# A change to a kernel

A Trainium2 kernel in Tile. Each change is traced through the code before it is run; then its result is given, and at the end why.

## The inputs

From the reference program:

~~~python
D_MODEL = 1024
BATCH = 1
SEQ = 1024
DEPTH = 2
DEC_BATCH = 1
DEC_SEQ = 32
PAST_LEN = 256
CHUNK = 64
N_MIXERS = 2
N_RET_LAYERS = (DEPTH + 1) // 2
N_GLA_LAYERS = DEPTH // 2
RET_HEADS = 4
RET_DK = D_MODEL // RET_HEADS
RET_DV = 2 * D_MODEL // RET_HEADS
RET_QK = RET_HEADS * RET_DK
RET_V = RET_HEADS * RET_DV
ROPE_BASE = 10000.0
GLA_HEADS = 4
GLA_DK = D_MODEL // 2 // GLA_HEADS
GLA_DV = D_MODEL // GLA_HEADS
GLA_QK = GLA_HEADS * GLA_DK
GLA_V = GLA_HEADS * GLA_DV
GLA_GATE_RANK = 16
GLA_TAU = 16.0
D_FF = 2816
CONV_W = 3
EPS = 1e-6
kernel_name = "hybrid_retention_gla_convffn_step"
_drawn_inputs = setup_inputs
def setup_inputs(seed: int = 0) -> dict:
    key = jax.random.key(seed)
    ks = jax.random.split(key, 24)
    nrm = lambda k, shape, s: jax.random.normal(k, shape, dtype=jnp.float32) * s
    D = D_MODEL
    return {
        "x_prompt": nrm(ks[0], (BATCH, SEQ, D), 1.0),
        "x_sample": nrm(ks[1], (DEC_BATCH, DEC_SEQ, D), 1.0),
        "state_ret": nrm(ks[2], (N_RET_LAYERS, DEC_BATCH, RET_HEADS, RET_DK, RET_DV), 0.5),
        "state_gla": nrm(ks[3], (N_GLA_LAYERS, DEC_BATCH, GLA_HEADS, GLA_DK, GLA_DV), 0.5),
        "cache_conv": nrm(ks[4], (DEPTH, DEC_BATCH, CONV_W - 1, 2 * D_FF), 1.0),
        "norm_mix": 1.0 + nrm(ks[5], (DEPTH, D), 0.02),
        "norm_ffn": 1.0 + nrm(ks[6], (DEPTH, D), 0.02),
        "norm_final": 1.0 + nrm(ks[7], (D,), 0.02),
        "ret_w_in": nrm(ks[8], (N_RET_LAYERS, D, 2 * RET_QK + 2 * RET_V), D ** -0.5),
        "ret_gn_g": 1.0 + nrm(ks[9], (N_RET_LAYERS, RET_HEADS, RET_DV), 0.02),
        "ret_w_out": nrm(ks[10], (N_RET_LAYERS, RET_V, D), RET_V ** -0.5),
        "gla_w_in": nrm(ks[11], (N_GLA_LAYERS, D, 2 * GLA_QK + 2 * GLA_V + GLA_GATE_RANK), D ** -0.5),
        "gla_w_a2": nrm(ks[12], (N_GLA_LAYERS, GLA_GATE_RANK, GLA_QK), GLA_GATE_RANK ** -0.5),
        "gla_b_a": nrm(ks[13], (N_GLA_LAYERS, GLA_QK), 0.01),
        "gla_norm_g": 1.0 + nrm(ks[14], (N_GLA_LAYERS, GLA_HEADS, GLA_DV), 0.02),
        "gla_w_out": nrm(ks[15], (N_GLA_LAYERS, GLA_V, D), GLA_V ** -0.5),
        "ffn_w_up": nrm(ks[16], (DEPTH, D, 2 * D_FF), D ** -0.5),
        "ffn_conv_w": nrm(ks[17], (DEPTH, CONV_W, 2 * D_FF), CONV_W ** -0.5),
        "ffn_conv_b": nrm(ks[18], (DEPTH, 2 * D_FF), 0.01),
        "ffn_w_down": nrm(ks[19], (DEPTH, D_FF, D), D_FF ** -0.5),
    }
def setup_inputs(seed=0):
    import zlib
    import numpy as np
    out = dict(_drawn_inputs(seed))
    spreads = {}
    factors = {'norm_final': 2.859,
     'ret_gn_g': 3.52,
     'gla_b_a': 8.0,
     'gla_norm_g': 6.459,
     'ffn_conv_b': 5.482}
    for name, (base, spread) in spreads.items():
        noise = np.random.default_rng([zlib.crc32(name.encode()), seed]).standard_normal(out[name].shape)
        drawn = base * np.exp(spread * noise) if base else spread * noise
        out[name] = __import__('jax').numpy.asarray(drawn.astype(out[name].dtype))
    for name, factor in factors.items():
        out[name] = (out[name] * factor).astype(out[name].dtype)
    return out
~~~

## The kernel

This version passes the check below. Parts that the changes do not touch are left out, as marked.

~~~python
from contextlib import ExitStack
import numpy as np
import concourse.bass as bass
import concourse.tile as tile
from concourse import mybir
from concourse._compat import with_exitstack
F32 = mybir.dt.float32
F32R = mybir.dt.float32r
U32 = mybir.dt.uint32
AF = mybir.ActivationFunctionType
ALU = mybir.AluOpType
PSUM = bass.MemoryType.PSUM
# ... lines 13 to 16 left out
TS = 32
T = TP + TS
PAST = 256
CH = [(0, 352), (352, 352), (704, 352)]
TH = 264
CQ = [(c * TH, TH) for c in range(4)]
CM = [(0, 384), (384, 384), (768, 288)]
RH, RDK, RDV = 4, 256, 512
GH, GDK, GDV = 4, 128, 256
NF = 22
# ... lines 27 to 32 left out
def minors(c):
    c0, n = CM[c]
# ... lines 35 to 42 left out
def trunk_kernel(ctx: ExitStack, tc: tile.TileContext, io):
    nc = tc.nc
    V, S, G, PE = nc.vector, nc.scalar, nc.gpsimd, nc.tensor
# ... lines 46 to 61 left out
    xh, xl = [XA[:, j * KT * T:(j + 1) * KT * T].rearrange("p (k t) -> p k t", k=KT) for j in range(2)]
    R = bp.tile([P, T], F32, tag="R", name="R")
    rc = bp.tile([P, 12], F32, tag="rc", name="rc")
    gcol = const("gcol", [P, 5, KT])
    ones = cp.tile([P, P], F32, tag="ones", name="ones")
    V.memset(ones, 1.0)
    epsc = cp.tile([P, 1], F32, tag="epsc", name="epsc")
    V.memset(epsc, EPS)
    cnt = [0]
    def uid():
        cnt[0] += 1
        return cnt[0]
    def raw_tile(name):
        return wp.tile([P, D], F32, tag="raw", name=name, bufs=3)
    def w_tile(name):
        return wp.tile([P, D], F32R, tag="w", name=name, bufs=10)
    def load_w(src, dst=None, after=None, queue=nc.sync, raw=None):
        i = uid()
        behind = None
        if raw is None:
            raw = raw_tile(f"raw{i}")
        else:
            raw, behind = raw
        load = queue.dma_start(raw, src)
        if behind is not None:
            order(load, behind)
        hi, lo = dst or (w_tile(f"whi{i}"), w_tile(f"wlo{i}"))
        ins = S.copy(hi, raw), V.tensor_tensor(lo, raw, hi.bitcast(F32), op=ALU.subtract)
        if after is not None:
            for a, b in zip(ins, after):
                if b is not None:
                    order(a, b)
        return hi, lo
    ahead, x_end, split_last, puts, turn_after = {}, [None], [None], [], []
    snap_after = [None]
    puts_after, wsl_last, behind, x_cast, split_cast = [None], [None], {}, [None], [None]
    def preload(*keys):
        for k in keys:
            ahead[k] = load_w(io[k[0]][k[1:]])
    def weights(*key, after=None):
        return ahead.pop(key) if key in ahead else load_w(io[key[0]][key[1:]], None, after)
    def proj(ps, w, c0, n):
        hi, lo = w
        for kt in range(KT):
            k = slice(kt * P, kt * P + P)
            rh = xh[:, kt, c0:c0 + n]
            PE.matmul(ps, hi[:, k], rh, start=kt == 0, stop=False)
            PE.matmul(ps, hi[:, k], xl[:, kt, c0:c0 + n], start=False, stop=False)
            mm = PE.matmul(ps, lo[:, k], rh, start=False, stop=kt == KT - 1)
        return mm
    sqb = [2]
    def sumsq(ss, kt, src, n, on_dve=False):
        def square(dst):
            if on_dve:
                V.tensor_tensor(dst, src, src, op=ALU.mult)
            else:
                S.activation(dst, src, AF.Square)
        s_ = ss[kt % len(ss)]
        if kt < len(ss):
            square(s_[:, :n])
            if n < 384:
                G.memset(s_[:, n:], 1.0)
        else:
            sq = nps[0].tile([P, 384], F32, tag="sq", name=f"sq{uid()}", bufs=sqb[0])
            square(sq[:, :n])
            eng = V if kt % 2 == 0 else G
            eng.tensor_tensor(s_[:, :n], s_[:, :n], sq[:, :n], op=ALU.add)
    def split_x(idx, src, kt, c0, n):
        g = gcol[:, idx, kt:kt + 1]
        ins = S.activation(xh[:, kt, c0:c0 + n], src, AF.Copy, scale=g)
        V.scalar_tensor_tensor(xl[:, kt, c0:c0 + n], src, g, xh[:, kt, c0:c0 + n].bitcast(F32),
                               op0=ALU.mult, op1=ALU.subtract)
        return ins
    last_r = [None]
    def rsqrt(r_, t_, m_):
        if table[0] is None:
            S.activation(t_, m_, AF.Sqrt)
            V.reciprocal(r_, t_)
        else:
            order(S.activation(t_, m_, AF.Ln), table[0])
            last_r[0] = S.activation(r_, t_, AF.Exp, scale=-0.5)
            order(last_r[0], table[0])
        V.tensor_tensor(t_, r_, r_, op=ALU.mult)
        V.scalar_tensor_tensor(t_, t_, -0.5, m_, op0=ALU.mult, op1=ALU.mult)
        return V.scalar_tensor_tensor(r_, t_, 1.5, r_, op0=ALU.add, op1=ALU.mult)
    def rms_a(ss, c, ps, again=False, after=None):
        i = uid()
        if again and c == 2:
            for s_ in ss:
                G.tensor_copy(s_[:, 288:384].rearrange("p (j t) -> p j t", j=3),
                              s_[:, 256:288].unsqueeze(1).to_broadcast([P, 3, TS]))
        for m in range(3):
            for s_ in ss:
                mm = PE.matmul(ps[:, m:m + 1], s_[:, m * P:m * P + P], ones[:, 0:1],
                               start=s_ is ss[0], stop=s_ is ss[-1])
                if after is not None:
                    order(mm, after)
        tm = nps[0].tile([P, 2, 3], F32, tag="tm", name=f"tm{i}", bufs=2)
        m_, t_ = tm[:, 0], tm[:, 1]
        r_ = rc[:, 3 * c:3 * c + 3]
        V.tensor_scalar(m_, ps[:, 0:3], 1.0 / D, EPS, op0=ALU.mult, op1=ALU.add)
        rsqrt(r_, t_, m_)
        dg = nps[0].tile([P, 3, P], F32, tag="dg", name=f"dg{i}", bufs=1)
        V.tensor_tensor(dg, ident.unsqueeze(1).to_broadcast([P, 3, P]),
                        r_.unsqueeze(2).to_broadcast([P, 3, P]), op=ALU.mult)
        return dg
    def rms_b(dg, c, ps, copy=True):
        c0, n = CM[c]
        mm = PE.matmul(ps[:, :n], ones, dg.rearrange("p m t -> p (m t)")[:, :n], start=True, stop=True)
        if copy:
            S.copy(R[:, c0:c0 + n], ps[:, :n])
        return mm
    table, last_silu = [None], [None]
    def silu(a):
        last_silu[0] = S.activation(a, a, AF.Silu)
        return last_silu[0]
    def ln_exp_table(after):
        table[0] = S.preload_act_table_set("natural_log_exp_and_others")
        if after is not None:
            order(table[0], after)
    joined, row_end = [], []
    def rms_row(ss, c0, n, ps, after=None, join=False):
        i = uid()
        if join:
            joined[:] = [G.tensor_tensor(ss[0][:, :n], ss[0][:, :n], ss[1][:, :n], op=ALU.add)]
            ss = ss[:1]
        ps = ps[:, :n]
        for j, s_ in enumerate(ss):
            mm = PE.matmul(ps, ones, s_[:, :n], start=j == 0, stop=j == len(ss) - 1)
            if not join:
                joined[:] = [mm]
            if after is not None:
                order(mm, after)
        m_ = nps[0].tile([P, 384], F32, tag="dg", name=f"rm{i}", bufs=1)[:, :n]
        t_ = nps[0].tile([P, 384], F32, tag="sq", name=f"rt{i}", bufs=2)[:, :n]
        r_ = R[:, c0:c0 + n]
        if table[0] is None:
            ins = V.tensor_scalar(m_, ps, 1.0 / D, EPS, op0=ALU.mult, op1=ALU.add)
            rsqrt(r_, t_, m_)
            return ins
        order(S.activation(t_, ps, AF.Ln, scale=1.0 / D, bias=epsc), table[0])
        last_r[0] = S.activation(r_, t_, AF.Exp, scale=-0.5)
        order(last_r[0], table[0])
        squared = S.activation(t_, r_, AF.Square)
        order(squared, table[0])
        ins = V.tensor_scalar(m_, ps, 1.0 / D, EPS, op0=ALU.mult, op1=ALU.add)
        V.scalar_tensor_tensor(t_, t_, -0.5, m_, op0=ALU.mult, op1=ALU.mult)
        row_end[:] = [V.scalar_tensor_tensor(r_, t_, 1.5, r_, op0=ALU.add, op1=ALU.mult), squared]
        return ins
    def new_ss(depth=1):
        return [nps[0].tile([P, 384], F32, tag="ss", name=f"ss{uid()}", bufs=2 * depth) for _ in range(2)]
    def sample_x(pl):
        xs = pl.tile([P, KT, P], F32R, tag="xs", name=f"xs{uid()}")
        for j in range(4):
            S.copy(xs[:, :, j * TS:j * TS + TS], (xh if j < 3 else xl)[:, :, TP:T].bitcast(F32))
        return xs
    def value_rows(ps, w, t0, xs, x):
        for kt in range(KT):
# ... lines 220 to 226 left out
            if kt:
                PE.matmul(ps[:3 * TS], xs[:, kt, 0:3 * TS], lo, start=False, stop=False)
            PE.matmul(ps, xs[:, kt], hi, start=kt == 0, stop=kt == KT - 1)
            if kt == 0:
                PE.matmul(ps[:3 * TS], xs[:, kt, 0:3 * TS], lo, start=False, stop=False)
    def stack_left(dst, src, scale):
        a, b, c, d = [dst[j:j + TS] for j in range(0, P, TS)]
# ... lines 234 to 237 left out
    def stack_v(dst, ps, r_):
        l = slice(2 * TS, 3 * TS)
# ... lines 240 to 250 left out
    def x_sums(X, x1, x2, plain=True, spare=None):
        lo, hi = slice(0, 4), slice(4, 8)
        b11, b21, b12, b22 = x1[:, lo], x1[:, hi], x2 and x2[:, lo], x2 and x2[:, hi]
        def split(o, v):
            def run():
                x_cast[0] = S.copy(X[o][:, 0], v)
                return V.tensor_tensor(X[o][:, 1], v, X[o][:, 0].bitcast(F32), op=ALU.subtract)
# ... lines 258 to 269 left out
    def seven(X, wsrc, sm, snap_room, begin, put, first):
# ... lines 271 to 343 left out
        def product(f, s, i, after):
# ... lines 345 to 352 left out
            if bank not in d:
                d[bank] = sm("pu")
            ps = d[bank][:, :TH]
            wh, wl = W[f][m]
            x = X[s][m]
# ... lines 358 to 387 left out
    scr_x = io["scr_x"]
# ... lines 389 to 413 left out
    def retention():
        es = ExitStack()
        qkp = es.enter_context(pool("qkp"))
        XP = XA.rearrange("p (c f j k t) -> p c f j k t", c=4, f=2, j=2, k=4)
# ... lines 418 to 452 left out
        def value_weights(h, after=(None, None)):
# ... lines 454 to 458 left out
        for h in range(RH):
# ... lines 460 to 462 left out
            qs = rp.tile([P, 2, 2, TS], F32, tag="qs", name=f"qs{uid()}", bufs=2)
            def before(m):
                i = uid()
                t0 = m * P
                L = P if m < 8 else TS
# ... lines 468 to 533 left out
                if m == 2 and h == 0:
                    for j in range(4):
                        for f in range(2):
                            S.copy(xs[:, 4 * f:4 * f + 4, j * TS:j * TS + TS].rearrange("p k (c t) -> p k c t", c=4),
# ... lines 538 to 540 left out
            def output(ctx):
# ... lines 542 to 582 left out
                def norm(sm, after=None, i=i, on=on, L=L, t0=t0, h=h, sg=sg, kept=kept):
                    pt = sm(f"pt{i}").rearrange("p (e t) -> p e t", e=4)
# ... lines 585 to 647 left out
    def ret_in(XP, qk_tile, cs, decays):
# ... lines 649 to 655 left out
        def sm(name):
            return pp.tile([P, 512], F32, tag="ps", name=f"{name}{uid()}", bufs=8)
# ... lines 658 to 661 left out
        X = [{1: XP[:, 2 * s, 0], 2: XP[:, 2 * s, 1], 5: XP[:, 2 * s + 1, 0], 3: XP[:, 2 * s + 1, 1]}
             for s in range(2)]
        def more(s, tile_):
            X[s].update(zip((6, 7, 4), [tile_[:, o * 8 * TH:(o + 1) * 8 * TH].rearrange(
# ... lines 666 to 705 left out
        def row(c, xms, after, behind=None):
# ... lines 707 to 709 left out
            for j in range(n):
                src, L = (xm[c][:, j + 2 - n], P) if n == 2 or j else (xms[:TS], TS)
# ... lines 712 to 717 left out
            ps = sm("pn")
            for j, (o, k, L, i0) in enumerate(((0, at, P, 0), (P, at + 1, P, 0), (2 * P, 0, TS, 8 * c))):
# ... lines 720 to 726 left out
        def parts(c, after=None):
# ... lines 728 to 731 left out
        def plain(j, c, ds=(0, 1), after=None):
            for d in ds:
                ps = sm("pj")[:, :TH]
# ... lines 735 to 746 left out
                elif c == 3:
                    last.append(lambda j=j, d=d, ps=ps: S.copy(qk0[c][:, j, d], ps))
# ... lines 749 to 751 left out
        held, last = [], []
# ... lines 753 to 759 left out
        def sums(s):
            x1, x2 = xr[2 * s], xr[2 * s + 1]
            a, b = x_sums(X[s], x1, x2, False)
# ... lines 763 to 796 left out
        weight_sums, product, weight_steps = seven(X, wsrc, sm, lambda: room("sn"), begin, put, {})
        V.memset(rr, 1.0)
        xms = w_tile("xms").bitcast(F32)
        warm = sm("pw")
# ... lines 801 to 808 left out
        nc.sync.dma_start(xms[:TS], io["xM_s"])
# ... lines 810 to 818 left out
        plain(1, 0, after=mm)
# ... lines 820 to 825 left out
        before = end[0]
# ... lines 827 to 836 left out
        plain(1, 2, after=mm)
# ... lines 838 to 844 left out
        for f in last:
# ... lines 846 to 886 left out
    def gla(closers):
# ... lines 888 to 894 left out
        def groups_of(c):
            return [(0, 3, P)] if c < 2 else [(0, 2, P), (2, 3, TS)]
        def qk_products(h, c):
            c0, n = CM[c]
# ... lines 899 to 906 left out
        def qk_out(c, ps):
            c0, n = CM[c]
# ... lines 909 to 914 left out
        def gate(h, c):
            c0, n = CM[c]
# ... lines 917 to 922 left out
            t2 = t384(g1, "t2", bufs=1)
            V.tensor_scalar(t2[:, :n], pz[:, :n], ba[:, h:h + 1], 0.0, op0=ALU.add, op1=ALU.min)
            expln(t1[:, :n], t1[:, :n], AF.Exp, scale=-1.0)
            expln(t1[:, :n], t1[:, :n], AF.Ln, bias=1.0)
            V.tensor_tensor(t2[:, :n], t2[:, :n], t1[:, :n], op=ALU.subtract)
            b = t384(g1, "b")
            V.tensor_tensor_scan(b[:, :n], smask[:, :n], t2[:, :n], 0.0, op0=ALU.mult, op1=ALU.add)
            return b
        def project(h, c):
            if (h, c) == (0, 1):
                qk = qk_out(c, qk_products(h, c))
                return gate(h, c), *qk
            b = gate(h, c)
            return b, *qk_out(c, qk_products(h, c))
        def weigh(h, c, bqk):
            b, q, k = bqk
            c0, n = CM[c]
            X = {}
            for s in LEVELS:
                ncol = n if s <= 16 else n // 128 * 128
                bv = b[:, :ncol].rearrange("p (m s) -> p m s", s=2 * s)
                nblk = ncol // (2 * s)
                x = t384(g1, f"x{s}")
                dv = xv = x[:, :ncol].rearrange("p (m s) -> p m s", s=2 * s)
                G.tensor_tensor(dv, bv, bv[:, :, s - 1:s].to_broadcast([P, nblk, 2 * s]), op=ALU.subtract)
                expln(dv[:, :, :s], dv[:, :, :s], AF.Exp, scale=-1.0 / TAU)
                expln(dv[:, :, s:], dv[:, :, s:], AF.Exp, scale=1.0 / TAU)
                kq = k[:, :ncol].rearrange("p (m s) -> p m s", s=2 * s)
                qq = q[:, :ncol].rearrange("p (m s) -> p m s", s=2 * s)
                for ins in (V.tensor_tensor(xv[:, :, :s], dv[:, :, :s], kq[:, :, :s], op=ALU.mult),
                            V.tensor_tensor(xv[:, :, s:], dv[:, :, s:], qq[:, :, s:], op=ALU.mult)):
                    if masked[0] is not None:
                        order(ins, masked[0])
                    elif s <= 16:
                        order(ins, features[2])
                X[s] = x
            e = t384(g1, "e", bufs=1)
            expln(e[:, :n], b[:, :n], AF.Exp, scale=1.0 / TAU)
            ins = V.tensor_tensor(e[:, :n], e[:, :n], q[:, :n], op=ALU.mult)
            order(ins, features[2] if masked[0] is None else masked[0])
            qh = t384(g2, "qh", F32R, 2)
            ql = t384(g2, "ql", F32R, 2)
            S.copy(qh[:, :n], e[:, :n])
            ins = V.tensor_tensor(ql[:, :n], e[:, :n], qh[:, :n].bitcast(F32), op=ALU.subtract)
            if masked[0] is not None:
                order(ins, masked[0])
            eL = g2.tile([P, 3], F32, tag="eL", name=f"eL{uid()}", bufs=2)
            kd = t384(g1, "kd", bufs=1)
            for mi, (o, t0, L) in enumerate(minors(c)):
                G.tensor_tensor(kd[:, o:o + L], b[:, o:o + L],
                                b[:, o + L - 1:o + L].to_broadcast([P, L]), op=ALU.subtract)
                expln(eL[:, mi:mi + 1], b[:, o + L - 1:o + L], AF.Exp, scale=1.0 / TAU)
            expln(kd[:, :n], kd[:, :n], AF.Exp, scale=-1.0 / TAU)
            V.tensor_tensor(kd[:, :n], kd[:, :n], k[:, :n], op=ALU.mult)
            return q, k, X, qh, ql, kd, eL
        def scores(h, c, w):
            q, k, X, qh, ql, kd, eL = w
            mins = minors(c)
            groups = groups_of(c)
            pa = pp.tile([P, 3, P], F32, tag="lv", name=f"pa{uid()}", bufs=2)
            for mi, (o, t0, L) in enumerate(mins):
                for a in range(0, L, TS):
                    PE.matmul(pa[a:a + TS, mi, :L], k[:, o + a:o + a + TS], q[:, o:o + L], start=True, stop=True)
                for s in (64, 32, 16):
                    for a in range(0, L, 2 * s):
                        if a + 2 * s > L:
                            continue
                        for b in range(a, a + s, TS):
                            e = min(b + TS, a + s)
                            PE.matmul(pa[b:e, mi, a + s:a + 2 * s], X[s][:, o + b:o + e],
                                      X[s][:, o + a + s:o + a + 2 * s], start=True, stop=True)
            A = t384(g1, "A", bufs=1)
            Av = A.rearrange("p (m i) -> p m i", i=P)
            for m0, m1, L in groups:
                first_mask[0] = masked[0] = V.tensor_tensor(Av[:L, m0:m1, :L], pa[:L, m0:m1, :L],
                                            dmask[:L, :L].unsqueeze(1).to_broadcast([L, m1 - m0, L]), op=ALU.mult)
            for l0 in range(0, len(LOW), 2):
                pl = pp.tile([P, 2, 3, P // 2], F32, tag="lv", name=f"pl{uid()}", bufs=2)
                two = [(li, LOW[li], pl[:, li - l0]) for li in (l0, l0 + 1)]
# ... lines 1002 to 1009 stand in the diff
                        M, B = m1 - m0, L // (2 * s)
                        masked[0] = V.copy_predicated(
                            Av[:L, m0:m1, :L].rearrange("p m (b t) -> p m b t", t=2 * s)[:, :, :, s:],
                            lmask[:L, li, :L // 2].rearrange("p (b t) -> p b t", t=s).unsqueeze(1).to_broadcast(
                                [L, M, B, s]),
                            p_[:L, m0:m1, :L // 2].rearrange("p m (b t) -> p m b t", t=s))
            if c == 1:
                second_mask[0] = masked[0]
            pkt = pp.tile([P, 3, P], F32, tag="lv", name=f"pkt{uid()}", bufs=2)
            for mi, (o, t0, L) in enumerate(mins):
                PE.transpose(pkt[:L, mi], kd[:, o:o + L], ident)
            Ahv, Alv, khv, klv = [t384(g2, t, F32R, 2).rearrange("p (m i) -> p m i", i=P)
                                  for t in ("Ah", "Al", "kh", "kl")]
            for m0, m1, L in groups:
                if L == TS:
                    stack_left(Ahv[:, m0, :L], Av[:L, m0, :L], 1.0)
                    stack_left(khv[:, m0], pkt[:L, m0], 1.0)
                    continue
                S.copy(Ahv[:L, m0:m1, :L], Av[:L, m0:m1, :L])
                V.tensor_tensor(Alv[:L, m0:m1, :L], Av[:L, m0:m1, :L], Ahv[:L, m0:m1, :L].bitcast(F32),
                                op=ALU.subtract)
                S.copy(khv[:L, m0:m1], pkt[:L, m0:m1])
                V.tensor_tensor(klv[:L, m0:m1], pkt[:L, m0:m1], khv[:L, m0:m1].bitcast(F32),
                                op=ALU.subtract)
            return Ahv, Alv, qh, ql, khv, klv, eL
        wv = {}
        state = {}
        def mix(h, c, u, late):
            Ah, Al, qh, ql, kh, kl, eL = u
            c0, n = CM[c]
            mins = minors(c)
            groups = groups_of(c)
            if c == 0:
                wv[h] = [load_w(io["w_gv"][h, t], None, (None, second_mask[0])) for t in range(2)]
                if h == GH - 1:
                    preload(("w_gg", 0), ("w_gg", 1))
                state[h] = None
            if (h, c) == units[-1]:
                oraw = w_tile(f"oraw{uid()}").bitcast(F32)[:, :3 * GDV].rearrange(
                    "p (m e) -> p m e", m=3)
            else:
                oraw = g2.tile([P, 3, GDV], F32, tag="oraw", name=f"oraw{uid()}", bufs=2)
            ss = g2.tile([P, 3, 4], F32, tag="gss", name=f"gss{uid()}", bufs=2)
            vs = {}
            def split_state(st, tag):
                sh = g2.tile([P, GDV], F32R, tag=f"gSh{tag}", name=f"gSh{uid()}", bufs=1 if tag else 2)
                sl = g2.tile([P, GDV], F32R, tag=f"gSl{tag}", name=f"gSl{uid()}", bufs=1)
                S.copy(sh, st)
                V.tensor_tensor(sl, st, sh.bitcast(F32), op=ALU.subtract)
                return sh, sl
            if c == 2:
                st = g2.tile([P, GDV], F32, tag="gSi", name=f"gS{uid()}")
                nc.sync.dma_start(st, io["state_gla"][h])
                s_in = st, *split_state(st, "i")
            def value(mi):
                o, t0, L = mins[mi]
                m = t0 // P
                pv = pp.tile([P, GDV], F32, tag="v", name=f"pv{uid()}", bufs=2)
                def wpart(kt):
# ... lines 1069 to 1072 left out
                if t0 >= TP:
                    stack_v(vh, pv, rc[:, 8:9])
                    vs[mi] = vh, None
# ... lines 1076 to 1080 left out
                vs[mi] = vh, vl
            def attend(mi):
                o, t0, L = mins[mi]
                vh, vl = vs[mi]
# ... lines 1085 to 1090 left out
                if samp:
                    PE.matmul(pu, kh[:, mi], vh, start=True, stop=True)
                else:
                    PE.matmul(pu, kh[:, mi], vh, start=True, stop=False)
                    PE.matmul(pu, kl[:, mi], vh, start=False, stop=False)
                    PE.matmul(pu, kh[:, mi], vl, start=False, stop=True)
                sn = g2.tile([P, GDV], F32, tag="gS", name=f"gS{uid()}", bufs=2)
                if cross:
                    V.scalar_tensor_tensor(sn, st, eL[:, mi:mi + 1], pu, op0=ALU.mult, op1=ALU.add)
# ... lines 1100 to 1106 left out
                if samp:
                    PE.matmul(po[:L], Ah[:, mi, :L], vh, start=True, stop=False)
                else:
                    PE.matmul(po, Ah[:, mi], vh, start=True, stop=False)
                    PE.matmul(po, Al[:, mi], vh, start=False, stop=False)
                    PE.matmul(po, Ah[:, mi], vl, start=False, stop=not cross)
# ... lines 1113 to 1116 left out
                S.activation(oraw[:L, mi], po[:L], AF.Square, accum_out=ss[:L, mi, 0:1])
                S.copy(oraw[:L, mi], po[:L])
# ... lines 1119 to 1126 left out
            def scaled():
                for m0, m1, L in groups:
# ... lines 1129 to 1139 left out
                    for mi in range(m0, m1):
                        V.tensor_scalar(oraw[:L, mi], oraw[:L, mi], ss[:L, mi, 2:3], None, op0=ALU.mult)
            def store(lv, room):
                for e in range(2):
                    pt = lv("pt")[:, :3 * P].rearrange("p (m i) -> p m i", m=3)
                    for mi, (o, t0, L) in enumerate(mins):
                        PE.transpose(pt[:, mi, :L], oraw[:L, mi, e * P:e * P + P], ident[:L, :L])
# ... lines 1147 to 1155 left out
        def gates_in(c):
            c0, n = CM[c]
            ps = pp.tile([P, 512], F32, tag="pj", name=f"pa{c0}", bufs=2)
# ... lines 1159 to 1197 left out
        tails.append(lambda sm: store[1](sm, lambda: w_tile(f"ot{uid()}").bitcast(F32)))
        es.close()
    scr_h = io["scr_h"]
    tails = []
    def run_tails(sm):
        while tails:
            tails.pop()(sm)
# ... lines 1205 to 1207 left out
    class Down:
        def __init__(self, nk, wsrc, hsrc, chunks, res, sm, keep, hold):
            self.nk, self.wsrc, self.hsrc, self.chunks, self.res, self.sm = nk, wsrc, hsrc, chunks, res, sm
# ... lines 1211 to 1216 left out
        def early(self, kt, after=None):
# ... lines 1218 to 1269 left out
        def run(self, room, evict, norm_a, norm_b, done, nxt=(), nxt_sums=lambda: None, pre=None):
            self.room = room
            nk, sm, keep = self.nk, self.sm, self.keep
            todo, ss, last = [], None, None
# ... lines 1274 to 1277 left out
            for c, (c0, n) in enumerate(self.chunks):
# ... lines 1279 to 1292 left out
                def mm(i, nt):
                    if nt not in ps:
                        ps[nt] = sm("pd")
# ... lines 1296 to 1301 left out
                for i, kt in enumerate(kts):
# ... lines 1303 to 1309 left out
                    if c == 0 and i == 3:
                        run_tails(sm)
# ... lines 1312 to 1319 left out
                    if c == 0 and i < 2 and self.banks:
                        if i == 0:
                            left = sm("pt")
                            ps.update({nt: sm("pd") for nt in range(KT - 1)})
# ... lines 1324 to 1349 left out
                    if i < J:
                        for nt in range(KT - 1):
                            mm(i, nt)
                        if i == J - 1:
                            dg[0] = self.rm = norm_a(c - 1, prev)
                            if pre is not None:
                                pre(last)
                    else:
# ... lines 1358 to 1366 left out
                        todo.extend(done(c - 1, last))
                last = xr
            return ss, todo, xr
    def ffn_up(l, X, fc, sm):
        cw, cc, cst, room = fc
        U, last_put = {}, [None]
        def put(f, j, s, half, op, t, b):
            u = U[f][:, j]
            t0 = (2 * s + half) * TH
            parts = [(2 + t0, 0, TH)] if t0 + TH <= TP else [(2 + t0, 0, TP - t0), (TP + 4, TP - t0, TS)]
# ... lines 1377 to 1383 left out
        def edges(f):
            u = U[f]
            ins = [G.memset(u[:, :, 0:2], 0.0)]
            ins += [G.tensor_copy(u[:, j, TP + 2:TP + 4], cc[:, j * NF + f]) for j in range(2)]
# ... lines 1388 to 1390 left out
        weight_sums, product, weight_steps = seven(X, lambda f: (io["w_up"][l, f], io["w_up"][l, NF + f]), sm,
                                     lambda: room("sn"), begin, put, FIRST)
        def conv(f):
            u, c = U.pop(f), room("c").rearrange("p (j t) -> p j t", j=2)
            for j in range(2):
                nt = j * NF + f
# ... lines 1397 to 1405 left out
            nc.sync.dma_start(scr_h[f, :, 0:TP], c[:, 0, 0:TP])
            nc.sync.dma_start(scr_h[f, :, TP:T], c[:, 0, TP + 2:T + 2])
        seq = [(k + 0.35 * (k == 10), 0, k) for k in range(7 * NF)]
        seq += [(k + 7.1 if k < 2 else 9.9 + 0.1 * k if k < 7 else max(k + 3.5, 7.3 + 0.6 * k), 1, k)
                for k in range(7 * NF)]
        at = {(0, 1, 6): (0, 1, 5), (1, 0, 3): (0, 1, 4), (1, 0, 4): (0, 1, 6), (1, 0, 5): (0, 1, 6), (2, 0, 0): (1, 0, 4)}
        def go(todo, early, after):
            ends = {}
            for n, (_, s, k) in enumerate(sorted(seq)):
                f, i = divmod(k, 7)
                if s == 0 and i == 2 + (f == 1) and 0 < f < NF - 1:
                    weight_sums(f + 1, (lo, row_end[1], lo) if f == 1 else None)
                if s == 0 and f == NF - 1 and i in (3, 6):
# ... lines 1419 to 1439 left out
                    order(split_cast[0], hi)
                    edges(1)
                if s == 1 and i == 6:
                    conv(f)
            nc.sync.dma_start(io["o_conv"][l], cst)
        return lambda: weight_sums(0), go
    def rooms(**rings):
        at = dict.fromkeys(rings, 0)
        def room(name):
            home, offs, size = rings[name]
            o = offs[at[name] % len(offs)]
            at[name] += 1
            return home[:, o:o + size]
        return room
    def ring(o, size, bufs, home):
        return home, [o + i * size for i in range(bufs)], size
    def second(l, scr, wg, wo, gncol, ntile, nxt):
        last = l == 1
        idx = 2 * l + 1
        es, en = ExitStack(), ExitStack()
        nps[0] = en.enter_context(pool(f"n{l}", side="right"))
        fp = es.enter_context(pool(f"f{l}", side="right"))
        pp = es.enter_context(pool(f"pps{l}", space=PSUM))
        def sm(name):
            return pp.tile([P, 512], F32, tag="ps", name=f"{name}{uid()}", bufs=8)
        cw = fp.tile([P, NUP, 4], F32, tag="cw", name=f"cw{l}")
        nc.sync.dma_start(cw, io["convp"][l])
        cc = fp.tile([P, NUP, 2], F32, tag="cc", name=f"cc{l}")
        nc.sync.dma_start(cc, io["cache"][l])
        cst = fp.tile([P, NUP, 4], F32, tag="cst", name=f"cst{l}")
        HR = fp.tile([P, 6 * TH], F32, tag="hr", name=f"HR{l}")
        ear = ExitStack()
        AR = ear.enter_context(pool(f"ar{l}", side="right")).tile([P, 16 * TH + 4 * (T + 4)], F32, tag="AR", name=f"AR{l}")
        ex = ExitStack()
        XH = ex.enter_context(pool(f"xh{l}")).tile([P, 16 * TH], F32R, tag="XH", name=f"XH{l}")
        XB = ex.enter_context(pool(f"xb{l}")).tile([P, 32 * TH], F32R, tag="XB", name=f"XB{l}")
        if wg:
            gn = fp.tile([P, ntile], F32, tag="gn", name=f"gn{l}")
            nc.sync.dma_start(gn, gncol)
            gt = rooms(o=ring(0, T, 3, AR), sg=ring(3 * T, T, 3, AR), t=(XB, [8 * TH + 4 * D, 0], 6 * TH))
            hg = [XH[:, q * 8 * TH:(q + 1) * 8 * TH].rearrange("p (k j t) -> p k j t", k=4, j=2) for q in range(2)]
            d1s[l].groups.update({(0, q): h for q, h in enumerate(hg)})
            for f in range(ntile):
                w = weights(wg, f)
                o, sg = gt("o"), gt("sg")
                nc.sync.dma_start(o, scr[f])
                for c, (c0, n) in enumerate(CH):
                    ps = sm("pg")
                    proj(ps[:, :n], w, c0, n)
                    V.tensor_tensor(sg[:, c0:c0 + n], ps[:, :n], R[:, c0:c0 + n], op=ALU.mult)
                run_tails(sm)
                silu(sg)
                V.scalar_tensor_tensor(sg, o, gn[:, f:f + 1], sg, op0=ALU.mult, op1=ALU.mult)
                t = gt("t").rearrange("p (c j t) -> p c j t", c=3, j=2)
                sv = sg.rearrange("p (c t) -> p c t", c=4)
                for h, l_, v in ((hg[f // 4][:, f % 4, 0], hg[f // 4][:, f % 4, 1], sv[:, 0]),
                                 (t[:, :, 0], t[:, :, 1], sv[:, 1:])):
                    S.copy(h, v)
                    V.tensor_tensor(l_, v, h.bitcast(F32), op=ALU.subtract)
                nc.sync.dma_start(io["scr_hg"][:, f // 4, :, f % 4].rearrange("c p j t -> p c j t"), t.bitcast(F32))
            ln_exp_table(last_silu[0])
        down = Down(NF, lambda k: io["w_down"][l, k], lambda k: scr_h[k], CM, scr_x, sm, range(6, 9), 3)
        with ex:
            X = x_room([(XB, 0), (XB, 1), (XB, 2), (XB, 3), (XH, 0), (XH, 1)])
            rest = rooms(xr=(AR, [16 * TH, 24 * TH, 8 * TH, 0], 8 * TH), kw=ring(8 * TH, 2 * D, 3, XB),
                         hq=ring(0, 8 * TH, 2, XH))
            def droom(name):
                v = rest(name)
                return (v[:, :D], v[:, D:]) if name == "kw" else v
            def evict(c, nt, a, ps, ss):
                ins = V.tensor_tensor(a, a, ps, op=ALU.add)
                sumsq(ss, nt, a, TH)
                c0, n = CQ[c]
                if nt % 2:
                    def store(x=d1.xr, behind=d1.asked):
                        order(G.dma_start(scr_x[:, nt - 1:nt + 1, c0:c0 + n], x[:, nt - 1:nt + 1]), behind)
                    if nt < KT - 1:
                        store()
                    else:
                        stores.append(store)
                return ins
            def norm(c, ss, after=None):
                ins = rms_row(ss, *CQ[c], sm("pn"), after, c < 3)
                stores.pop()(behind=joined[0])
                return ins
            first, stores = [], []
            def pre(xr, dst=None):
                for kt in range(KT):
                    ins = S.activation((xr if dst is None else dst)[:, kt], xr[:, kt], AF.Copy,
                                       scale=gcol[:, idx, kt:kt + 1])
                    if dst is None:
                        order(ins, last_r[0])
            def done(c, xr, spare=None):
                c0, n = CQ[c]
                def scale(k):
                    def run(behind=None):
                        a = xr[:, k:k + 4]
                        ins = V.tensor_tensor(a, a, R[:, c0:c0 + n].unsqueeze(1).to_broadcast([P, 4, n]), op=ALU.mult)
                        if behind is not None:
                            order(ins, behind)
                    return run
                if c % 2 == 0:
                    first.append(xr)
                    a, b = x_sums(X[c // 2], xr, None)
                    return [scale(0), a, scale(4), b]
                a, b = x_sums(X[c // 2], first[-1], xr, True, spare)
                return [scale(0)] + a + [scale(4)] + b
            d1 = d1s[l]
            d1.sm = sm
            if l == 0:
                d1.homes = {k: (XA[:, o * 8 * TH:], 1) for k, o in ((3, 2), (8, 3), (9, 4), (10, 5), (11, 6))}
                d1.homes.update({2: (XA[:, 7 * 8 * TH:], 2), 4: (XB, 2)})
                d1.spare = HR
            uroom = rooms(u=(AR, [16 * TH, 16 * TH + 2 * (T + 4)], 2 * (T + 4)), sn=ring(0, TH, 6, HR),
                          c=ring(0, 2 * (T + 2), 1, AR))
            sums, go = ffn_up(l, X, (cw, cc, cst, uroom), sm)
            ss, todo, xr = d1.run(droom, evict, norm, None, done, (), sums, pre)
            later(todo, len(todo))
            o = 16 * TH + 2 * (T + 4)
            gx = AR[:, o:o + 8 * TH].rearrange("p (k t) -> p k t", k=KT)
            go([lambda after: (norm(3, ss, after), pre(xr, gx))] + done(3, gx, xr[:, 0:4]), down.early, d1.last_mm)
        def second_room(dp):
            rest = rooms(xr=ring(0, KT * 384, 2, AR), hr=ring(0, 384, 4, HR), sq=ring(KT * 768, 384, 6, AR))
            def room(name):
                if name == "kw":
                    v = dp.tile([P, 2, D], F32R, tag="kw", name=f"kw{uid()}", bufs=3)
                    return v[:, 0], v[:, 1]
                if name in ("hh", "hl"):
                    return dp.tile([P, 384], F32R, tag=name, name=f"{name}{uid()}", bufs=6)
                return rest(name)
            return room
        if last:
            ln_exp_table(last_silu[0])
            with pool("db") as dp:
                final_phase(down, second_room(dp), sm)
            ear.close()
            es.close()
            en.close()
            return
        ln_exp_table(last_silu[0])
        gc = ExitStack()
        gla_constants(gc.enter_context(pool("gc")))
        held = []
        with pool("db") as dp:
            def evict(c, nt, a, ps, ss):
                c0, n = CM[c]
                V.tensor_tensor(a, a, ps, op=ALU.add)
                def rest():
                    split_x(2, a, nt, c0, n)
                    sumsq(ss, nt, a, n)
                    nc.sync.dma_start(scr_x[:, nt, c0:c0 + n], a)
                held.append(rest)
                while held and (c < 2 or nt == KT - 1):
                    held.pop(0)()
            ss, todo, xr = down.run(second_room(dp), evict,
                                    lambda c, ss: rms_a(ss, c, sm("pn")), lambda c, dg: rms_b(dg, c, sm("pr")),
                                    lambda c, xr: [], nxt)
        def tail(sm):
            rms_b(rms_a(ss, 2, sm("pn"), True), 2, sm("pr"))
        tails.append(tail)
        ear.close()
        es.close()
        gla([en.close])
        gc.close()
    def final_phase(down, room, sm):
        def scale_g(a, nt):
            return S.activation(a, a, AF.Copy, scale=gcol[:, 4, nt:nt + 1])
        squares = []
        def evict(c, nt, a, ps, ss):
            V.tensor_tensor(a, a, ps, op=ALU.add)
            n = a.shape[1]
            if c < 2:
                sumsq(ss, nt, a, n)
                scale_g(a, nt)
                return
            sq = (ss[nt] if nt < 2 else room("sq"))[:, :n]
            squares.append(sq)
            S.activation(sq, a, AF.Square)
            if 0 < nt < KT - 2:
                V.tensor_tensor(squares[0], squares[0], sq, op=ALU.add)
            if nt < KT - 2:
                scale_g(a, nt)
        def norm(c, ss):
            rms_row(ss, *CM[c], sm("pn"), None, c < 2)
        def scale(c, xr, kt, m=2):
            c0, n = CM[c]
            a = xr[:, kt:kt + m]
            V.tensor_tensor(a, a, R[:, c0:c0 + n].unsqueeze(1).to_broadcast([P, m, n]), op=ALU.mult)
            (S if c == 2 and kt % 4 else nc.sync).dma_start(io["o_y"][:, kt:kt + m, c0:c0 + n], a)
        def done(c, xr):
            return [lambda kt=kt: scale(c, xr, kt) for kt in range(0, KT, 2)]
        down.by_tile = 3
        ss, todo, xr = down.run(room, evict, norm, None, done)
        norm(2, squares[0:1] + squares[6:])
        for nt in range(KT - 2, KT):
            order(scale_g(xr[:, nt], nt), row_end[1])
        for kt, m in ((0, 2), (2, 2), (4, 2), (6, 1), (7, 1)):
            scale(2, xr, kt, m)
    d1s = [Down(16, lambda k: io["w_ro"][k], None, CQ, io["xT"], None, range(5, 8), 4),
           Down(8, lambda k: io["w_go"][k], None, CQ, scr_x, None, range(0, 3), 3)]
    d1s[0].gsrc = lambda c, q: io["scr_hr"][c, q]
    d1s[1].gsrc = lambda c, q: io["scr_hg"][c - 1, q]
    d1s[0].kts = {c: [5, 6, 7, 4, 2, 3, 0, 1] + list(range(8, 16)) for c in range(1, 4)}
    d1s[1].stay, d1s[1].kts = True, {3: [3, 0, 1, 4, 5, 6, 7, 2]}
    d1s[0].banks = (0, 1, 2, 3), (4, 5, 6, 7)
    retention()
    second(0, None, None, "w_ro", None, 16, [("w_gqk", 0, 0), ("w_gqk", 0, 1)])
    second(1, scr_og, "w_gg", "w_go", io["ggn"], 8, [])
def _quarters(a):
    n, m = TP // 4, TS // 4
    return np.concatenate([a[..., s] for c in range(4)
                           for s in (slice(c * n, c * n + n), slice(TP + c * m, TP + c * m + m))], -1)
def _constants():
    f = np.float32
    e = (-np.arange(128, dtype=f) / f(128.0)).astype(np.float64)
    inv = np.power(10000.0, e).astype(f)
    pos = np.concatenate([np.arange(TP), PAST + np.arange(TS)]).astype(f)
    ang = (inv[:, None] * pos[None, :]).astype(f).astype(np.float64)
    c = {"cos": _quarters(np.cos(ang).astype(f)), "sin": _quarters(np.sin(ang).astype(f))}
    i = np.arange(P)
    rmask = np.zeros((P, RH, P), np.float64)
    rcol = np.zeros((P, RH, 4), np.float64)
    for h in range(RH):
        g = GAMMA[h]
        rmask[:, h, :] = np.where(i[:, None] <= i[None, :], RDK ** -0.5 * g ** (-(i[:, None] + 1.0)), 0.0)
        rcol[:, h, 0] = g ** (127.0 - i) * RDK ** -0.5
        rcol[:, h, 1] = np.where(i < TS, g ** np.maximum(31.0 - i, 0.0), 0.0) * RDK ** -0.5
        rcol[:, h, 2] = g ** (i + 1.0)
        rcol[:, h, 3] = g ** (2.0 * (i + 1.0))
    c["rmask"] = rmask.astype(f)
    c["rcol"] = rcol.astype(f)
    c["ident"] = np.eye(P, dtype=f)
    j, q = i[:, None], i[None, :]
    def level(s):
        return (j // (2 * s) == q // (2 * s)) & (j % (2 * s) < s) & (q % (2 * s) >= s)
    c["dmask"] = ((j == q) | level(64) | level(32) | level(16)).astype(f)
    c["lmask"] = np.stack([level(s)[:, i % (2 * s) >= s] for s in LOW], 1).astype(np.uint32)
    sm = np.ones((P, 384), f)
    sm[:, ::P] = 0.0
    c["smask"] = sm
    return c
def _layout(inp):
    a = {k: np.asarray(v) for k, v in inp.items()}
    asc = np.ascontiguousarray
    def ktiles(w):
        n = w.shape[1] // P
# ... lines 1686 to 1718 left out
    d["w_down"] = asc(a["ffn_w_down"].reshape(2, NF, P, D))
# ... lines 1720 to 1732 left out
_SCRATCH = {"scr_hg": (3, 2, P, 4, 2, TH), "scr_x5": (2, P, 2, 4, TH), "scr_q": (RH - 1, 4, P, 2, 2, TH), "scr_sg": (16, P, T),
            "scr_hr": (4, RH, P, 4, 2, TH), "scr_og": (8, P, T), "scr_h": (NF, P, T), "scr_x": (P, KT, T)}
def kernel(**inputs):
# ... lines 1736 to 1739 left out
    io = {}
    for name, a in arrays.items():
        io[name] = nc.dram_tensor(name, a.shape, mybir.dt.from_np(a.dtype), kind="ExternalInput").ap()
    for name, shape in _OUTS.items():
        io[name] = nc.dram_tensor(name, shape, F32, kind="ExternalOutput").ap()
    for name, shape in _SCRATCH.items():
        io[name] = nc.dram_tensor(name, shape, F32, kind="Internal").ap()
# ... lines 1747 to 1761 left out
~~~

## The check

Each version is built for the chip and then run in the instruction-level simulator with its race detector on. The run must end, and the outputs must be finite and agree with the reference within bounds. A version can fail by a data race, a semaphore race, a deadlock, NaN or inf, wrong values, a read of memory that it has not written, or a refusal by the build. The simulator fills memory that was never written with NaN and refuses most reads of bytes that still belong to an earlier tile. Tile gives a tile its slot at its first write; tiles of one tag take their slots in the order in which the code first writes them, while other ready work may be reordered; a deadlock over slots is found when the kernel is built.

## Change 1, to the kernel above

~~~diff
--- before.py
+++ after.py
@@ -1002,8 +1002,9 @@
                 for li, s, p_ in two:
                     for mi, (o, t0, L) in enumerate(mins):
                         for a in range(0, L, TS):
-                            PE.matmul(p_[a:a + TS, mi, :L // 2], X[s][:, o + a:o + a + TS],
-                                      X[s][:, o:o + L].rearrange("p (b t) -> p b t", t=2 * s)[:, :, s:],
+                            h = a // 2
+                            PE.matmul(p_[a:a + TS, mi, h:h + TS // 2], X[s][:, o + a:o + a + TS],
+                                      X[s][:, o + a:o + a + TS].rearrange("p (b t) -> p b t", t=2 * s)[:, :, s:],
                                       start=True, stop=True)
                 for li, s, p_ in two:
                     for m0, m1, L in groups:
~~~

### Trace

1. The diff has one hunk, in `scores`, in the loop that fills `pl`.
 - It adds `h = a // 2`, a Python integer.
 - The output shrinks from `p_[a:a + TS, mi, :L // 2]` to `p_[a:a + TS, mi, h:h + TS // 2]`. This is PSUM, tag "lv", bufs=2.
 - The moving operand shrinks from `X[s][:, o:o + L]` to `X[s][:, o + a:o + a + TS]`, with the same rearrange. The stationary operand, flags, tags and matmul count are unchanged.

2. Shapes of the new matmul. `LOW` itself is left out, but `pa` takes s = 64, 32 and 16, so the low levels are the smaller ones, of which 8 is the largest possible. For s=8, 32 columns view as b=2, t=16, and `[:, :, s:]` leaves 2×8 = 16 columns. For s=1 it is b=16, t=2, again 16 columns. The output is 32 rows by 16 columns, so the shapes agree. Starts a = 0, 32, 64, 96 are legal tile positions. Operands stay F32 in SBUF and the output F32 in PSUM. Legality closes.

3. Do the values land in the right columns? In the old layout, query i in the upper half of its 2s block stood at column (i // 2s)·s + i % 2s − s. With i = a + i', and a a multiple of 2s, the column is a/2 plus the local one. For a=64 the new output is columns 32:48, which are the old columns for queries 64 to 95. Placement closes on `h = a // 2`.

4. Are the dropped products ever needed? `level(s)` demands `j // (2 * s) == q // (2 * s)`, and 2s ≤ 16 divides 32, so every masked-in pair has key and query in one 32-block. Outside the diagonal blocks `lmask` is zero. Arithmetically the result needs only what is still computed.

5. Which bytes of `pl` are now written? Take c=0, mi=0, L=128, one level:
 - a=0 writes rows 0:32, columns 0:16.
 - a=32 writes rows 32:64, columns 16:32.
 - a=64 writes rows 64:96, columns 32:48.
 - a=96 writes rows 96:128, columns 48:64.

 Each row has 16 of 64 columns written. The other 48 are written by no printed line for this tile; before, each matmul wrote `:L // 2` = 64 columns in its 32 rows, so all were covered. For c=2, mi=2, L=32, only a=0 runs and writes columns 0:16, which is all of `:L // 2`. That case is unaffected.

6. Does the consumer read only the diagonal? `V.copy_predicated` takes as data `p_[:L, m0:m1, :L // 2].rearrange(...)`: for c=0 that is rows 0:128, minors 0 to 2, all 64 columns. The access pattern is rectangular and names the unwritten columns. The mask decides which results are stored in `Av`, not which addresses the operand covers. The Trainium skill does not say that a predicated copy skips its source reads.

7. What lies in those columns? `pl` is a fresh tile per `l0`, tag "lv", two slots shared with `pa` and `pkt`. On the first (h, c), `pa` is first written first, then `pl` for l0=0, so that `pl` takes the other slot. Its unwritten columns hold bytes from an earlier PSUM pool, or were never written. The next `pl` reuses a slot of the same tag, where `pa` had written its minors over all rows. There the unwritten columns still belong to `pa`. No memset or other write to `pl` stands between the matmul loop and the copy, since the diff shows the two loops adjacent. Either way the read is of bytes that this tile never wrote, which the check refuses.

8. Could `start=True` initialise the rest of the bank? The Trainium skill's page on PSUM says that such a matmul clears the written-bits over the 2 KiB bank and its quadrants, not the data; unwritten bytes keep old contents. So it fills nothing. The repeated clears do no harm among these matmuls, since each is a complete group with `stop=True`.

9. Order and slots: PE writes and the VectorE read still touch the same tile, so the dependency remains, and tag order and count are unchanged. No race or cycle arises from the hunk. NaN in masked-out columns would not be selected into `Av`, so E and F would come only if the read were allowed.

10. Weighing: the finding of steps 5 to 7 holds on every schedule, at the first `scores` call with L=128. The products kept are correct, but the full-width predicated read covers 48 unwritten columns per row. The forecast is a refused read of unwritten or stale PSUM. The remaining doubt is whether the simulator judges a predicated source only where its mask is set.

Verdict before the run: it reads memory that it has not written, or goes out of bounds (chance of passing: 13 in 100).

### Result

The version read memory that it had not written, or went out of bounds.

~~~text
RuntimeError: Attempt to read data for psum tensor pl1085_17558 (id: 531) accessed memory that's potentially conflicting with
  - pr1061_17339 (line 1153, id: 524)
~~~

## Trying a fix

Steps 5 to 7 found this: `pl1085_17558` (id 531) is read by `V.copy_predicated` at its unwritten columns. Their owner is `pr1061_17339` (id 524, left-out line 1153), not `pa`. The copy must read each diagonal block alone; a memset would restore full-width writes.

~~~diff
--- before.py
+++ after.py
@@ -1009,10 +1009,12 @@
                 for li, s, p_ in two:
                     for m0, m1, L in groups:
-                        M, B = m1 - m0, L // (2 * s)
-                        masked[0] = V.copy_predicated(
-                            Av[:L, m0:m1, :L].rearrange("p m (b t) -> p m b t", t=2 * s)[:, :, :, s:],
-                            lmask[:L, li, :L // 2].rearrange("p (b t) -> p b t", t=s).unsqueeze(1).to_broadcast(
-                                [L, M, B, s]),
-                            p_[:L, m0:m1, :L // 2].rearrange("p m (b t) -> p m b t", t=s))
+                        M, B = m1 - m0, TS // (2 * s)
+                        for a in range(0, L, TS):
+                            h = a // 2
+                            masked[0] = V.copy_predicated(
+                                Av[a:a + TS, m0:m1, a:a + TS].rearrange("p m (b t) -> p m b t", t=2 * s)[:, :, :, s:],
+                                lmask[a:a + TS, li, h:h + TS // 2].rearrange("p (b t) -> p b t", t=s).unsqueeze(
+                                    1).to_broadcast([TS, M, B, s]),
+                                p_[a:a + TS, m0:m1, h:h + TS // 2].rearrange("p m (b t) -> p m b t", t=s))
             if c == 1:
                 second_mask[0] = masked[0]
~~~

Each copy now names exactly the 32 rows and 16 columns that one matmul per minor wrote, and `lmask` is zero elsewhere, so `Av` keeps its values. All operands start at partition `a`, and the sample minor already uses this block shape. The new risk is four copies per full group: `masked[0]` keeps only the last, so the order edges bind fewer instructions and the schedule may shift. Tags and first writes stay, so passing is likely. Chance of passing: 88 in 100.

The patched version passed the check.

The run confirms that reading block by block cures the fault; the patched version was not run on a chip. The narrowed matmuls stay whole. Given up is the single predicated copy per group: a group with L=128 now takes four for each level. The cause's "not `pa`" bears on this message alone: step 7 names `pa` only for the next `pl`. The order edges do not bind fewer instructions than before: the printed `order` calls are unchanged, and `masked[0]` named one copy, the last, before the patch too.

## Why change 1 failed

The deciding rule comes from the check's description: most reads of bytes that still belong to an earlier tile are refused, and the message shows that this one is. `lmask` chooses what is stored in `Av`; it does not narrow the operand that is read. Before the change `:L // 2` in each row strip protected the copy. On a chip the result should likely not suffer, since the mask is zero at every unwritten place; this was not run.

The trace in hindsight. Step 6 decided it, together with the count in step 5. The doubt in step 10, whether a predicated source is judged only where its mask is set, is settled: it is not. The second place in step 7, a later `pl` over the bytes of `pa`, was not reached by the failing run; in the patched version each copy reads only what the matmuls wrote, which removes it too. The values of `LOW` are left out, so steps 2 and 4 rest on an inference from the levels in `pa`. One point of step 7 is likely false: it takes the stale bytes of the first `pl` from an earlier PSUM pool or from no tile, while the message gives line 1153 for `pr1061_17339`, among the left-out lines inside `gla`, so that tile was probably made in `gla` itself. The forecast does not depend on this point.

To carry over. When the writes into a tile are narrowed, compare the written region with the full access pattern of every instruction that reads the tile. A predicate does not narrow that pattern for the check: the simulator refused this read at masked-out source elements.
